# A change to a kernel

A Trainium2 kernel in raw Bass. Each change is traced through the code before it is run; then its result is given, and at the end why.

## The inputs

From the reference program:

~~~python
D_MODEL = 1024
BATCH = 1
SEQ = 512
DEPTH = 2
HEAD_DIM = 64
RET_HEADS = 8
DIL_HEADS = 8
SB_HEADS = D_MODEL // HEAD_DIM
RET_WIDTH = RET_HEADS * HEAD_DIM
DIL_WIDTH = DIL_HEADS * HEAD_DIM
SB_WIDTH = SB_HEADS * HEAD_DIM
HYB_IN = 4 * RET_WIDTH + 3 * DIL_WIDTH
D_FF = 2816
BLOCK = 128
RET_CHUNK = 128
RET_ROPE_THETA = 10000.0
ROPE_THETA = 500000.0
ROPE_DIM = HEAD_DIM // 4
DILATED_PATTERNS = ((128, 1), (512, 4), (2048, 16))
NORM_EPS = 1e-6
GN_EPS = 1e-5
N_EVEN = (DEPTH + 1) // 2
N_ODD = DEPTH // 2
MIX_WIDTH = D_MODEL
POOL_WIDTH = D_MODEL // 2
POOL_WINDOWS = (2, 4, 8, 16)
POOL_GROUPS = len(POOL_WINDOWS)
POOL_GC = POOL_WIDTH // POOL_GROUPS
NSA_HEADS = (MIX_WIDTH - POOL_WIDTH) // HEAD_DIM
KV_GROUPS = 2
HEADS_PER_GROUP = NSA_HEADS // KV_GROUPS
N_BRANCH = 3
CMP_LEN = 32
CMP_STRIDE = 16
SEL_LEN = 64
SEL_TOPN = 16
WINDOW = 512
Q_BLOCK = 128
D_FF_2 = 4 * D_MODEL
ROPE_THETA_2 = 10000.0
EPS = 1e-6
NEG = -1e30
FORCED_SCORE = 1e4
def setup_inputs(seed=0):
    out = dict(first_inputs(seed))
    for name, value in second_inputs(seed + 1).items():
        if name != "x":
            out[name + "_2"] = value
    return out
def setup_inputs(seed=0):
    import zlib
    import numpy as np
    out = dict(_drawn_inputs(seed))
    spreads = {}
    factors = {'ffn1_norm': 3.903,
     'ffn2_norm': 5.185,
     'ret_gn': 6.666,
     'final_norm': 2.67,
     'b_mod_2': 2.736,
     'norm1_2': 6.794,
     'q_norm_2': 8.0,
     'k_norm_2': 8.0}
    for name, (base, spread) in spreads.items():
        noise = np.random.default_rng([zlib.crc32(name.encode()), seed]).standard_normal(out[name].shape)
        drawn = base * np.exp(spread * noise) if base else spread * noise
        out[name] = __import__('jax').numpy.asarray(drawn.astype(out[name].dtype))
    for name, factor in factors.items():
        out[name] = (out[name] * factor).astype(out[name].dtype)
    return out
~~~

## The kernel

This version passes the check below. Parts that the changes do not touch are left out, as marked.

~~~python
from contextlib import ExitStack
import numpy as np
import concourse.bass as bass
from concourse import mybir
P = 128
SEQ = 512
D = 1024
KC = D // P
TB = SEQ // P
HD = 64
DEPTH = 2
D_FF = 2816
D_FF_2 = 4096
RET_W = 512
SLAB = 2048
FF_CHUNKS = D_FF // P
FF2_HALF = D_FF_2 // P // 2
N_CMP, CMP_LEN, CMP_STRIDE = 31, 32, 16
POOL_WINDOWS = (2, 4, 8, 16)
NEG = -1e30
EPS, GN_EPS = 1e-6, 1e-5
# ... lines 22 to 27 left out
CONST_COLS = {}
PARAM_COLS = {}
def layout(table, items):
    at = 0
    for name, width in items:
# ... lines 33 to 46 left out
class Cursor:
    def __init__(self):
        self.slab = 0
        self.proj = 0
# ... lines 51 to 61 left out
        self.rope = 0
# ... lines 63 to 68 left out
        self.attg = 0
        self.yt = 0
# ... lines 71 to 78 stand in the diff
        for i in range(lo, hi):
            step(i, i)
# ... lines 81 to 86 left out
def hybrid_stack_kernel(nc, A, out, stop=None):
    def slab_cols(w, c0, c1):
        return ("cols", w, c0, c1)
    phases = []
# ... lines 91 to 97 left out
    for l in range(L):
        ffn(3 * l, wslice("ffn1_w_in", l), wslice("ffn1_w_out", l))
        phases.append(("norm", 3 * l + 1, None))
        if l % 2 == 0:
            w = A["hyb_w_in"][0]
            def turn(*chunks, of):
                phases.append(("rope", [8 + i for i in chunks]) + of)
            of = ("rot", "cos", "sin")
            phases.append(("projT", w, [0, 256, 512], 8, None))
            turn(0, 1, of=of)
            phases.append(("projT", w, [768], 14, None))
            turn(2, 3, of=of)
            phases.append(("projT", w, [1536], 16, None))
            turn(4, 5, of=of)
# ... lines 112 to 129 stand in the diff
            w = A["sb_w_in"][0]
            for half in range(2):
                o = 512 * half
                phases.append(("projT", w, [o, o + 256, 1024 + o, 1280 + o], 8, HD ** -0.5))
                phases.append(("projV", w, [2048 + o, 2304 + o], 0))
# ... lines 135 to 161 left out
            phases.append(("outp", wslice("w_ff2_2", l), half * FF2_HALF, FF2_HALF // 2, ("mod", l, 5), "act"))
    if stop is not None:
# ... lines 164 to 170 stand in the diff
        place = [16512]
        def sb(name, shape, dt=F32, at=None):
            words = int(np.prod(shape[1:]))
            offset = place[0] if at is None else at
            t = nc.alloc_sbuf_tensor_at(name, shape, dt, offset=offset)
            if at is None:
# ... lines 177 to 182 left out
        w_hi = sb("w_hi", [P, 2, SLAB], F32R)
        w_lo = sb("w_lo", [P, 2, SLAB], F32R)
        h_hi = sb("h_hi", [P, KC, SEQ], F32R)
        h_lo = sb("h_lo", [P, KC, SEQ], F32R)
# ... lines 187 to 192 left out
        nbuf = sb("nbuf", [P, 2, SEQ])
# ... lines 194 to 201 left out
        gates = sb("gates", [P, TB, 24])
        small = sb("small", [P, 64])
        rcol = sb("rcol", [P, TB])
# ... lines 205 to 210 stand in the diff
        w2 = sb("w2", [P, 2, HD])
        hid = sb("hid", [P, 2, 32])
        k_cmp = sb("k_cmp", [P, 2, 32])
        v_cmp = sb("v_cmp", [P, 2, 4 * HD])
        p_cmp = nbuf[:, :, :].rearrange("p a t -> p (a t)").rearrange("p (i h n) -> p i h n", i=TB, h=8)
        assert place[0] <= 229368, place[0]
        ps = ctx.enter_context(nc.psum_tensor("ps", [P, 8, SEQ], F32))
        mod_rows = nc.dram_tensor("mod_rows", (DEPTH * 6, D), F32, kind="Internal").ap()
        def C(name, lo=0, n=None):
            at, width = CONST_COLS[name]
            return consts[:, at + lo:at + (width if n is None else lo + n)]
        def PR(name, i, n=1):
            at, _ = PARAM_COLS[name]
# ... lines 224 to 267 left out
        THREE = ((0, 0), (0, 1), (1, 0))
        def proj_piece_T(pe, e, bank, piece, inc, ks=range(KC), before=None, after=None):
# ... lines 270 to 281 left out
        def keep_warm(pe, bank, n=1):
            for _ in range(n):
                pe.matmul(ps[:, bank], h_hi[:, 0, 0:P], h_hi[:, 0], start=True, stop=True)
# ... lines 285 to 315 left out
        def pe_proj(pe, c, n, kind):
# ... lines 317 to 322 left out
            def step(j, e):
# ... lines 324 to 327 left out
                bank = 4 + 2 * ((q0 + e) % 2)
                if kind == "G":
                    wbuf, hbuf = (w_hi, w_lo), (h_hi, h_lo)
                    for k in range(KC):
                        for m, (a, b) in enumerate(THREE):
                            mm = pe.matmul(ps[0:24, bank], wbuf[a][:, (s0 + e) % 2, k * 256:k * 256 + 24], hbuf[b][:, k],
                                           start=(k == 0 and m == 0), stop=(k == KC - 1 and m == 2))
                    mm.then_inc(s["slab_used"], 1)
# ... lines 336 to 340 left out
                width = 256
                wbuf, hbuf = (w_hi, w_lo), (h_hi, h_lo)
                for t in range(TB):
                    o = ps[:, bank + t // 2, (t % 2) * 256:(t % 2) * 256 + width]
                    for k in range(KC):
                        for m, (a, b) in enumerate(THREE):
                            mm = pe.matmul(o, hbuf[b][:, k, t * P:(t + 1) * P],
                                           wbuf[a][:, (s0 + e) % 2, k * 256:k * 256 + width],
                                           start=(k == 0 and m == 0), stop=(k == KC - 1 and m == 2))
                mm.then_inc(s["slab_used"], 1)
# ... lines 351 to 353 left out
                    step(j, j)
                lo = 2 - q0
# ... lines 356 to 361 stand in the diff
            def products(e, half, d, first, final):
                for m, (a, b) in enumerate(THREE):
                    at = half * D + d * P
                    mm = pe.matmul(ps[:, d], wbuf[a][:, (s0 + e) % 2, at:at + P],
# ... lines 366 to 368 left out
            def begin(j):
                pe.wait_ge(s["w_lo_done"], j + (s0 + 1))
# ... lines 371 to 376 left out
            pe.wait_ge(s["evac_act"], c.proj - 1)
            pe.wait_ge(s["evac_dve"], c.proj - 1)
            for d in early:
                products(0, 0, d, True, False)
            pe.wait_ge(s["evac_act"], c.proj)
            pe.wait_ge(s["evac_dve"], c.proj)
            for d in (last_banks, last_banks + 1):
                products(0, 0, d, True, False)
            for d in range(KC):
                mm = products(0, 1, d, False, False)
            mm.then_inc(s["slab_used"], 1)
            def step(j, e):
                begin(j)
                for half in range(2):
                    for d in range(KC):
                        mm = products(e, half, d, False, False)
                mm.then_inc(s["slab_used"], 1)
            first_then_pairs(pe, 1, n - 1, step)
            begin(n - 1)
            for d in update_order(c):
                products(n - 1, 0, d, False, False)
                mm = products(n - 1, 1, d, False, True)
                mm.then_inc(s["slab_used" if d == update_order(c)[-1] else "bank_done"], 1)
# ... lines 400 to 403 left out
        def beside_proj(eng, c, n, last, step_work, split, a_split=None):
# ... lines 405 to 407 left out
            if a_split is None:
                run_steps(eng, c, n, last, step)
            else:
                first_then_pairs(eng, 0, n - 1, lambda j, e: step(j, e, True))
                a_split(eng, c, 0, 0, n)
                a_split(eng, c, 1, 1, n)
# ... lines 414 to 429 stand in the diff
                              ALU.subtract).then_inc(s["a_lo_done"], 1)
        def beside_outp(eng, c, n, last, split, a_split, begun):
            s0 = c.slab
# ... lines 433 to 436 left out
            def step(j, e, more, ahead):
                eng.wait_ge(s["slab_used"], j + (s0 + 1))
# ... lines 439 to 449 left out
        def pe_rope(pe, c, xs, rot):
            for i, (x, o) in enumerate(xs):
                n = c.rope + i
                if n >= 2:
                    pe.wait_ge(s["rope_sin"], n - 1)
                pe.matmul(o, C(rot), x, start=True, stop=True).then_inc(s["rope_rot"], 1)
            c.rope += len(xs)
# ... lines 457 to 463 stand in the diff
                eng.wait_ge(s["rope_cos"], n + 1)
                eng.wait_ge(s["rope_sin"], n + 1)
                eng.tensor_tensor(x, xc, xs_, ALU.add).then_inc(s["rope_done"], 1)
            c.rope += len(xs)
        def hn_width(x):
            return [(b, min(P, x.shape[-1] - b * P)) for b in range((x.shape[-1] + P - 1) // P)]
        def pe_hn_sum(pe, c, sqs, col):
            c.hnsq += len(sqs)
            pe.wait_ge(s["hn_sq"], c.hnsq)
            for j, x in enumerate(sqs):
                for b, m in hn_width(x):
                    at = col + 8 * j + 2 * b
                    mm = pe.matmul(ps[0:m, 3, at:at + 2], x[:, b * P:b * P + m], C("head_cols"), start=True, stop=True)
            mm.then_inc(s["hn_sum"], 1)
# ... lines 478 to 481 left out
        def dve_hn_factor(eng, c, m, w, col, upto=None, eps=EPS):
            c.hnb += 1
            ms, y, u = (hn_s[0:m, a, 0:w] for a in range(3))
            eng.wait_ge(s["hn_sum"], c.hnb if upto is None else upto)
            link(eng, eng.tensor_scalar(ms, ps[0:m, 3, col:col + w], eps, None, ALU.add), "hn_ms")
            eng.wait_ge(s["hn_rms"], c.hnb)
            link(eng, eng.reciprocal(y, y))
# ... lines 489 to 495 stand in the diff
                at = 8 * j + 2 * b
                mm = pe.matmul(o[:, b * P:b * P + m], r[0:m, at:at + 2].rearrange("p h d -> p (h d)"),
                               C("ident")[0:m, 0:m], start=True, stop=True)
            mm.then_inc(s["hn_bcast"], 1)
        def dve_hn_scale(eng, c, x, o, gain):
            c.hn += 1
            eng.wait_ge(s["hn_bcast"], c.hn)
            eng.scalar_tensor_tensor(x, x, gain, o, ALU.mult, ALU.mult).then_inc(s["hn_done"], 1)
        def att_jobs(spec):
            return [(g, h) for g in range(len(spec["groups"])) for h in range(8)]
        def qk_rows(h):
            return slice((h % 2) * HD, (h % 2) * HD + HD)
        def s_bank(a):
            return ps[:, (0, 1, 7)[a % 3]]
# ... lines 510 to 513 left out
        def pe_attention(pe, c, spec):
# ... lines 515 to 517 left out
            for g, (I, br, first, last) in enumerate(spec["groups"]):
                if last:
                    y_at[8 * g + 7 + 7] = I
            done = 0
            for i in range(n + 9):
                if i < n:
                    g, h = jobs[i]
                    I, br = spec["groups"][g][:2]
# ... lines 526 to 532 stand in the diff
                    I = spec["groups"][g][0]
                    a = c.att + i - 2
                    if a >= 2:
                        pe.wait_ge(s["att_pt"], a - 1)
                    keep_warm(pe, 2 + a % 2, 2)
# ... lines 538 to 542 left out
                if 3 <= i <= n + 2:
                    g, h = jobs[i - 3]
                    I, br = spec["groups"][g][:2]
# ... lines 546 to 549 left out
                    for b in range(I + 1):
                        mm = pe.matmul(ps[:, 4 + ag % 2, h * HD:(h + 1) * HD], scr[:, 4 + a % 2, b * P:(b + 1) * P],
                                       spec["v"](br, h, b), start=(b == 0), stop=(b == I))
                    mm.then_inc(s["att_o"], 1)
# ... lines 554 to 623 left out
        def dve_group(eng, c, spec, g):
# ... lines 625 to 631 left out
                link(eng, eng.tensor_tensor(rec, rec, spec["gate"](I, br), ALU.mult))
# ... lines 633 to 635 left out
            ins = eng.tensor_tensor(dst.rearrange("p (h d) -> p h d", h=8), o,
# ... lines 637 to 644 left out
        def link(eng, ins, also=None):
            name = "dve_chain" if eng is nc.vector or "Vector" in type(eng).__name__ else "act_chain"
            if also is not None:
                name = also
            links[name] = links.get(name, 0) + 1
            ins.then_inc(s[name], 1)
            eng.wait_ge(s[name], links[name])
        @block.sync
        def _(sp):
            c = Cursor()
            sp.dma_start(params[:, :], A["params"]).then_inc(s["in_loaded"], 16)
            def rows(w):
# ... lines 657 to 669 left out
            for pi, ph in enumerate(phases):
                if ph[0] == "proj":
                    kind, w, off = ph[2][0]
                    def fill(dst, j):
# ... lines 674 to 679 left out
                    load(len(ph[2]), fill)
                elif ph[0] == "outp":
                    w, c0, n = ph[1:4]
                    def fill(dst, j):
                        wr = w.rearrange("(k p) n -> k p n", p=P)
                        return [(dst[:, a * D:(a + 1) * D],
# ... lines 686 to 692 stand in the diff
                            return [(d3[:, a * 4:a * 4 + 4, :], rows(ph[1])[:, a * 4:a * 4 + 4, col:col + 256])
                                    for a in range(2)]
                        load(1, fill)
                elif ph[0] == "projG":
                    def fill(dst, j):
# ... lines 698 to 701 left out
                elif ph[0] == "rope" and not decays_asked:
                    decays_asked = True
                    sp.wait_ge(s["x_ready"], KC * sum(q[0] == "outp" for q in phases[:pi]))
                    sp.dma_start(scr[:, 0:8], A["decays"].rearrange("h p t -> p h t")).then_inc(s["dec_loaded"], 16)
                elif ph[0] == "nsa_pre" and ph[2] == 0:
                    l = ph[1]
                    before = phases[:pi]
                    sp.wait_ge(s["x_ready"], KC * sum(q[0] == "outp" or q[2:] == ("final",) for q in before))
                    for g in range(2):
                        rows_g = slice(g * HD, g * HD + HD)
                        sp.dma_start(scr[rows_g, 4:12].rearrange("p a t -> p (a t)").rearrange("p (b l o) -> p b l o", b=2, l=CMP_LEN),
                                     A["cmp_w1_2"][l].rearrange("b (l d) o -> d b l o", d=HD)).then_inc(s["cm_w"], 16)
                        sp.dma_start(w2[rows_g], A["cmp_w2_2"][l].rearrange("b d o -> d b o")).then_inc(s["cm_w"], 16)
                    sp.wait_ge(s["h_lo_done"], KC * sum(q[0] == "norm" and q[2] != "final" for q in before))
                    sp.dma_start(pool_w, A["pool_w_2"][l].rearrange("g c d -> c g d")).then_inc(s["cm_w"], 16)
            sp.wait_ge(s["x_ready"], KC * sum(ph[0] == "outp" or ph[2:] == ("final",) for ph in phases))
# ... lines 718 to 737 stand in the diff
            "v": lambda br, h, b: nsa_v[:, b, br * P + (h // 4) * HD:br * P + (h // 4) * HD + HD],
        }
# ... lines 740 to 745 stand in the diff
        sb_scr = scr[:, :, :].rearrange("p a t -> p (a t)")
        sb_at = {0: 0, 1: SEQ, 3: SEQ + 3 * P, 2: 2 * SEQ}
        def sb_packed(kind, h, J):
            at = (2 * kind + h % 2) * (2 * SEQ + 2 * P) + sb_at[J]
            return sb_scr[:, at:at + SEQ - J * P]
# ... lines 751 to 763 left out
        def windows(kv):
            return scr[:, 2 * kv:2 * kv + 2].rearrange("p a t -> p (a t)")[:, 0:CMP_LEN * N_CMP].rearrange(
# ... lines 766 to 783 stand in the diff
                    split(eng, c.slab + 2, c.slab)
                else:
                    c.late_split = lambda n=c.slab: split(eng, n + 2, n)
                if ph[0] == "projG":
                    if mine == 0:
                        eng.copy(gates_T, ps[0:24, bank]).then_inc(s[name], 1)
                    else:
                        eng.wait_ge(s[name], c.proj)
                        eng.sem_inc(s[name], 1)
# ... lines 793 to 803 stand in the diff
                    eng.wait_ge(s["rstd_done"], c.norm)
                    for b in range(TB):
                        dst, src = evac_projection(ph, i, bank, b // 2)
                        ins = eng.mul(dst[:, b % 2], src[:, b % 2], rcol[:, b:b + 1])
                    ins.then_inc(s[name], 1)
                else:
                    if c.proj:
                        eng.wait_ge(s[name], c.proj)
                    eng.sem_inc(s[name], 1)
                c.slab += 1
                c.proj += 1
        def wait_projections(eng, c):
            eng.wait_ge(s["evac_act"], c.proj)
            eng.wait_ge(s["evac_dve"], c.proj)
        @block.tensor
        def _(pe):
            c = Cursor()
            pe.wait_ge(s["in_loaded"], 32)
            for ph in phases:
# ... lines 823 to 846 left out
                elif ph[0] == "rope":
                    pe.wait_ge(s["evac_dve"], c.proj - 1)
                    pe_rope(pe, c, rope_xs(c, ph[1]), ph[2])
# ... lines 850 to 872 stand in the diff
                        pe.wait_ge(s["ret_copy"], 4)
                        for g in (0, 1):
                            pe.matmul(ps[:, g], C("bones"), act[:, g], start=True, stop=True).then_inc(s["ret_mean"], 1)
                    elif step == 1:
                        pe_hn_sum(pe, c, [nbuf[:, 0], nbuf[:, 1]], 0)
                        pe.wait_ge(s["ret_cen"], 2)
                        for g in (2, 3):
                            pe.matmul(ps[:, g - 2], C("bones"), act[:, g], start=True, stop=True).then_inc(s["ret_mean"], 1)
                    elif step == 2:
# ... lines 882 to 894 stand in the diff
                    pe_attention(pe, c, dil_spec)
                    pe.wait_ge(s["yt_y"], c.yt)
                elif ph[0] == "stick":
                    wait_projections(pe, c)
                    b0, h0 = c.sb, c.sbh
                    def sb_z(h, J):
# ... lines 901 to 903 left out
                        pe.matmul(sb_bank(b)[:, 0:SEQ - J * P], act[qk_rows(h), K0 + h // 2, J * P:(J + 1) * P],
                                  act[qk_rows(h), Q0 + h // 2, J * P:], start=True, stop=True).then_inc(s["sb_z"], 1)
                    def sb_a(h, J):
                        b = b0 + 4 * h + 3 - J
                        W = SEQ - J * P
# ... lines 909 to 911 left out
                        mm = pe.matmul(o[:, 0:W], C("neg_tri"), sp_of(J), start=False, stop=(J == 3),
                                       skip_group_check=True)
                        if J < 3:
                            if J < 2:
                                pe.wait_ge(s["sb_sum"], 2 * (h0 + h) + 2 - J)
                            mm = pe.matmul(o[:, P:W], C("neg_one"), sp_of(3) if J == 2 else sb_tail(J),
                                           start=False, stop=True, skip_group_check=True)
                        mm.then_inc(s["sb_a"], 1)
                    def sb_o(h):
                        pe.wait_ge(s["sb_cut"], b0 + 4 * h + 4)
                        pair = (h0 + h) // 2
                        if h % 2 == 0 and pair >= 2:
                            pe.wait_ge(s["sb_y"], pair - 1)
                        for J in range(TB):
                            mm = pe.matmul(ps[qk_rows(h), 4 + pair % 2, J * P:], head_v[:, J, h * HD:(h + 1) * HD],
# ... lines 927 to 1039 left out
        def _(eng):
# ... lines 1041 to 1046 left out
            for pi, ph in enumerate(phases):
                last = pi == last_slabs
                if ph[0] == "norm":
# ... lines 1050 to 1068 left out
                    if ph[2] not in (None, "final"):
                        for i, k in enumerate(c.order):
                            eng.wait_ge(s["h_full"], KC * (c.hnorms - 6) + i + 1)
                            at = ph[2][0] * 48 + ph[2][1] * KC + k
# ... lines 1073 to 1079 left out
                elif ph[0] == "proj":
                    def work(j, e, bank, split):
                        q = c.proj + e
                        eng.wait_ge(s["slab_used"], j + (c.slab + 1))
                        if split:
                            split()
                        if ph[1] == "swiglu":
                            eng.wait_ge(s["gate_normed"], j + (c.proj - c.relus + 1))
                            eng.activation(stage[:, q % 2, 0:SEQ], stage[:, q % 2, 0:SEQ], ACT.Silu
                                           ).then_inc(s["evac_act"], 1)
                        else:
                            eng.wait_ge(s["evac_dve"], j + (c.proj - 1))
                            eng.activation(stage[:, q % 2].rearrange("p (a t) -> p a t", a=2), ps[:, bank:bank + 2],
                                           ACT.Relu).then_inc(s["evac_act"], 1)
                    n = len(ph[2])
                    c.relus = c.proj - c.swiglus
                    beside_proj(eng, c, n, last, work, split_hi, a_split_hi)
# ... lines 1097 to 1102 stand in the diff
                    if c.pending_split and phases[pi + 1:] and phases[pi + 1][0] == "proj":
                        c.pending_split()
                        c.pending_split = None
                elif ph[0] in ("projT", "projV", "projG"):
# ... lines 1107 to 1112 stand in the diff
                        eng.activation(act[:, 16:20], act[:, 16:20], ACT.Silu).then_inc(s["ret_gate"], 1)
                    if step in (1, 2):
                        act_hn_root(eng, c, P, 16)
                    if step in (0, 1):
                        if step == 1:
                            eng.wait_ge(s["hn_sum"], 1)
                        for i in range(2):
                            g = 2 * step + i
                            eng.wait_ge(s["ret_cen"], g + 1)
                            eng.activation(nbuf[:, i], act[:, g], ACT.Square).then_inc(s["hn_sq"], 1)
# ... lines 1123 to 1128 left out
                elif ph[0] == "stick":
# ... lines 1130 to 1132 left out
                    def sb_abs(i):
                        b, W = b0 + i, SEQ - (3 - i % 4) * P
# ... lines 1135 to 1138 left out
                    def sb_exp(i):
                        b, W = b0 + i, SEQ - (3 - i % 4) * P
                        eng.wait_ge(s["sb_abs"], b + 1)
                        eng.activation(sb_u(b, W), sb_u(b, W), ACT.Exp, scale=-1.0).then_inc(s["sb_e"], 1)
                    def sb_ln(i):
                        b, W = b0 + i, SEQ - (3 - i % 4) * P
# ... lines 1145 to 1222 left out
        def _(eng):
# ... lines 1224 to 1226 left out
            for g in range(DEPTH * 6):
# ... lines 1228 to 1253 left out
                if part == 5:
# ... lines 1255 to 1259 left out
                    for half in range(2):
                        scale = mods[:, l * 48 + (3 * half + 1) * KC:l * 48 + (3 * half + 2) * KC]
                        eng.tensor_scalar(gmod[:, l, half], scale, 1.0, None, ALU.add).then_inc(s["gmod_one"], 1)
                        eng.wait_ge(s["gmod_one"], 2 * l + half + 1)
                        ins = eng.tensor_tensor(gmod[:, l, half], gmod[:, l, half],
                                                PR("norms", (7 + 2 * l + half) * KC, KC), ALU.mult)
# ... lines 1266 to 1268 left out
            n_sum = n_tail = 0
            for pi, ph in enumerate(phases):
                if ph[0] != "nsa":
                    continue
                l = ph[1]
                n_proj = sum(slabs_of(q) for q in phases[:pi] if q[0] in ("proj", "projT", "projV", "projG")) - 1
                eng.wait_ge(s["evac_act"], n_proj)
                eng.wait_ge(s["evac_dve"], n_proj)
                for g, win in enumerate(POOL_WINDOWS):
                    u = act[:, 8 + g]
                    cur, span = u, 1
                    for a in range(g + 1):
                        nxt = sums[a % 2]
                        eng.tensor_copy(nxt[:, 0:span], cur[:, 0:span]).then_inc(s["pl_sum"], 1)
# ... lines 1283 to 1290 left out
                    eng.tensor_scalar(mean[:, 16:], cur[:, 16:], 1.0 / win, None, ALU.mult).then_inc(s["pl_tail"], 1)
                    n_tail += 2
                    eng.wait_ge(s["pl_tail"], n_tail)
                    eng.tensor_tensor(u, mean, u, ALU.subtract).then_inc(s["pl_x"], 1)
                    eng.wait_ge(s["pl_x"], 4 * l + g + 1)
        @block.vector
        def _(eng):
# ... lines 1298 to 1301 left out
            for pi, ph in enumerate(phases):
                last = pi == last_slabs
# ... lines 1304 to 1368 left out
                elif ph[0] == "proj":
                    def work(j, e, bank, split):
                        q = c.proj + e
                        st = stage[:, q % 2]
                        if ph[1] == "swiglu":
                            eng.wait_ge(s["slab_used"], j + (c.slab + 1))
                            eng.tensor_tensor(st[:, 0:SEQ], ps[:, bank], rstd[:, :], ALU.mult).then_inc(s["gate_normed"], 1)
                            eng.tensor_tensor(st[:, SEQ:], ps[:, bank + 1], rstd[:, :], ALU.mult).then_inc(s["up_normed"], 1)
# ... lines 1377 to 1379 left out
                            eng.wait_ge(s["evac_act"], j + (c.proj + 1))
                            dst = act[:, bass.ds(j, 1), :].rearrange("p a t -> p (a t)")
                            eng.tensor_tensor(dst, st[:, 0:SEQ], st[:, SEQ:], ALU.mult).then_inc(s["evac_dve"], 1)
                        else:
                            if split:
                                split()
                            eng.wait_ge(s["evac_act"], j + (c.proj + 1))
                            dst = act[:, bass.ds(j * 2, 2), :]
                            st = st.rearrange("p (a t) -> p a t", a=2)
                            eng.tensor_tensor(dst, st, st, ALU.mult).then_inc(s["evac_dve"], 1)
# ... lines 1390 to 1393 left out
                    beside_proj(eng, c, n, last, work, split_lo, a_split_lo)
                    if ph[1] == "swiglu":
                        c.swiglus += n
# ... lines 1397 to 1402 stand in the diff
                    def update(i, ph=ph, order=c.order, base=base, slabs=c.slab):
                        d = order[i]
                        if ph[4][0] in ("half", "one"):
                            g = 0.5 if ph[4][0] == "half" else 1.0
                        else:
                            at = ph[4][1] * 48 + ph[4][2] * KC + d
# ... lines 1409 to 1411 left out
                        else:
                            eng.wait_ge(s["slab_used"], slabs)
# ... lines 1414 to 1426 left out
                elif ph[0] == "rope":
                    eng.wait_ge(s["evac_dve"], c.proj)
                    dve_rope(eng, c, rope_xs(c, ph[1]), ph[3], ph[4], rope_tmp)
                elif ph[0] == "retention":
                    wait_projections(eng, c)
                    eng.wait_ge(s["dec_loaded"], 16)
# ... lines 1433 to 1448 stand in the diff
                    step = ph[1]
# ... lines 1450 to 1452 left out
                    def scale(g, bank):
                        dve_hn_scale(eng, c, act[:, g], ps[:, bank], PR("ret_gn", g))
                        eng.wait_ge(s["hn_done"], c.hn)
                        eng.wait_ge(s["ret_gate"], 1)
                        eng.tensor_tensor(act[:, g], act[:, g], act[:, 16 + g], ALU.mult).then_inc(s["ret_y"], 1)
# ... lines 1458 to 1555 left out
                elif ph[0] == "nsa_pre":
                    l, step = ph[1:]
                    tmp = scr[:, 4:8]
                    if step == 0:
                        wait_projections(eng, c)
                        for kv in range(2):
                            src = act[:, 16 + 3 * kv].rearrange("p (n j) -> p j n", j=CMP_STRIDE)
                            for a in range(2):
                                pe_ = PR("pe", (2 * l + kv) * CMP_LEN + a * CMP_STRIDE, CMP_STRIDE)
                                ins = eng.tensor_tensor(windows(kv)[:, a * CMP_STRIDE:(a + 1) * CMP_STRIDE],
# ... lines 1566 to 1605 left out
        at, width = CONST_COLS[name]
# ... lines 1607 to 1700 left out
~~~

## The check

Each version is built for the chip and then run in the instruction-level simulator with its race detector on. The run must end, and the outputs must be finite and agree with the reference within bounds. A version can fail by a data race, a semaphore race, a deadlock, NaN or inf, wrong values, a read of memory that it has not written, or a refusal by the build. The simulator fills memory that was never written with NaN and refuses most reads of bytes that still belong to an earlier tile.

## Change 1, to the kernel above

~~~diff
--- before.py
+++ after.py
@@ -71,8 +71,7 @@
         self.sb = 0
         self.sbh = 0
         self.pool = 0
-        self.cmp = 0
-        self.cmpb = 0
+        self.second = 0
 def first_then_pairs(eng, lo, hi, step):
     pairs = (hi - lo) // 2
     if pairs < 2:
@@ -112,18 +111,14 @@
             phases.append(("projT", w, [1792], 18, None))
             turn(6, 7, of=of)
             phases.append(("projV", w, [1024, 1280], 0))
-            phases.append(("retention",))
-            of = ("rot_dil", "cos_dil", "sin_dil")
-            for i in range(3):
-                phases.append(("projT", w, [2048 + 256 * i], 8 + 2 * i, None))
-                phases.append(("group_norm", i))
-            phases.append(("projT", w, [2816], 14, None))
+            phases.append(("retention", w, [2048 + 256 * i for i in range(4)]))
+            phases.append(("group_norm", 0))
+            phases.append(("projV", w, [3072], 0))
+            phases.append(("group_norm", 1))
+            phases.append(("projV", w, [3328], 1))
+            phases.append(("group_norm", 2))
             phases.append(("group_norm", 3))
-            turn(0, 1, of=of)
-            phases.append(("projV", w, [3072], 0))
-            turn(2, 3, 4, of=of)
-            phases.append(("projV", w, [3328], 1))
-            turn(5, 6, 7, of=of)
+            turn(3, 7, of=("rot_dil", "cos_dil", "sin_dil"))
             phases.append(("dilated",))
             phases.append(("outp", A["hyb_w_out"][0], 0, KC // 2, ("one",), "mix"))
         else:
@@ -164,7 +159,7 @@
         phases = phases[:stop]
     def slabs_of(ph):
         return {"proj": lambda: len(ph[2]), "outp": lambda: ph[3], "projT": lambda: len(ph[2]),
-                "projV": lambda: len(ph[2]), "projG": lambda: 1}.get(ph[0], lambda: 0)()
+                "projV": lambda: len(ph[2]), "projG": lambda: 1, "retention": lambda: len(ph[2])}.get(ph[0], lambda: 0)()
     N_SLABS = sum(slabs_of(ph) for ph in phases)
     last_slabs = max(i for i, ph in enumerate(phases) if slabs_of(ph))
     with ExitStack() as ctx:
@@ -205,6 +200,7 @@
         scr = sb("scr", [P, 12, SEQ], F32, at=scr_at)
         hn_s = sb("hn_s", [P, 3, 16])
         hn_r = act[:, 4:6].rearrange("p a t -> p (a t)").rearrange("p (w d) -> p w d", d=HD)
+        gn_r = scr[:, 0:2].rearrange("p a t -> p (a t)").rearrange("p (w d) -> p w d", d=HD)
         hn_rk = act[:, 6].rearrange("p (w d) -> p w d", d=HD)
         cm_s = sb("cm_s", [P, 2, 32])
         pool_w = rstd[:, :].rearrange("p (g d) -> p g d", g=4)
@@ -356,6 +352,27 @@
             first_then_pairs(pe, lo, n, step)
             c.slab += n
             c.proj += n
+        def dense_T(pe, c, n):
+            for _ in range(n):
+                pe.wait_ge(s["w_lo_done"], c.slab + 1)
+                pe.wait_ge(s["evac_act"], c.proj - 1)
+                pe.wait_ge(s["evac_dve"], c.proj - 1)
+                bank = 4 + 2 * (c.proj % 2)
+                wbuf, hbuf = (w_hi, w_lo), (h_hi, h_lo)
+                for piece in range(2):
+                    for k in range(KC):
+                        at = k * 256 + piece * P
+                        for m, (a, b) in enumerate(THREE):
+                            mm = pe.matmul(ps[:, bank + piece], wbuf[a][:, c.slab % 2, at:at + P], hbuf[b][:, k],
+                                           start=(k == 0 and m == 0), stop=(k == KC - 1 and m == 2))
+                            if piece == 1 and k == KC - 1 and m == 2:
+                                mm.then_inc(s["slab_used"], 1)
+                                c.slab += 1
+                                c.proj += 1
+                            yield
+        def advance(fill, n):
+            for _ in range(n):
+                next(fill, None)
         def pe_outp(pe, c, n):
             s0, r0 = c.slab, c.outp
             wbuf, abuf = (w_hi, w_lo), (a_hi, a_lo)
@@ -414,16 +431,21 @@
                 step(n - 1, n - 1, not last)
             c.slab += n
             c.proj += n
+        def a_chunks(c, j):
+            if not isinstance(j, int):
+                return act[:, bass.ds(j * 2, 2), :]
+            at = 2 * j + (c.second if j >= 2 else 0)
+            return act[:, at:at + 2, :]
         def a_split_hi(eng, c, j, e, ahead=0):
             if not isinstance(j, int) or j >= 2:
                 eng.wait_ge(s["slab_used"], j + (c.slab - 1))
-            src = act[:, bass.ds(j * 2, 2), :] if not isinstance(j, int) else act[:, 2 * j:2 * j + 2, :]
+            src = a_chunks(c, j)
             if ahead:
                 eng.wait_ge(s["evac_dve"], c.proj + 4)
             eng.copy(a_hi[:, (c.outp + e) % 2].rearrange("p (a t) -> p a t", a=2), src).then_inc(s["a_hi_done"], 1)
         def a_split_lo(eng, c, j, e, ahead=0):
             eng.wait_ge(s["a_hi_done"], j + (c.outp + 1))
-            src = act[:, bass.ds(j * 2, 2), :] if not isinstance(j, int) else act[:, 2 * j:2 * j + 2, :]
+            src = a_chunks(c, j)
             r = (c.outp + e) % 2
             eng.tensor_tensor(a_lo[:, r].rearrange("p (a t) -> p a t", a=2), src,
                               a_hi[:, r].bitcast(F32).rearrange("p (a t) -> p a t", a=2),
@@ -457,7 +479,10 @@
         def dve_rope(eng, c, xs, cos, sin, tmp):
             for i, (x, o) in enumerate(xs):
                 n, width = c.rope + i, x.shape[-1]
-                xc, xs_ = tmp[:, n % 2, 0:width], tmp[:, 2 + n % 2, 0:width]
+                deep = tmp.shape[1] == 4
+                xc, xs_ = tmp[:, n % 2 if deep else 0, 0:width], tmp[:, 2 + n % 2 if deep else 1, 0:width]
+                if n and not deep:
+                    eng.wait_ge(s["rope_done"], n)
                 eng.tensor_tensor(xc, x, C(cos, 0, width), ALU.mult).then_inc(s["rope_cos"], 1)
                 eng.wait_ge(s["rope_rot"], n + 1)
                 eng.tensor_tensor(xs_, o, C(sin, 0, width), ALU.mult).then_inc(s["rope_sin"], 1)
@@ -489,7 +514,8 @@
             link(eng, eng.tensor_tensor(u, ms, y, ALU.mult))
             link(eng, eng.tensor_tensor(u, u, y, ALU.mult))
             link(eng, eng.tensor_scalar(u, u, -0.5, 1.5, ALU.mult, ALU.add))
-            link(eng, eng.tensor_tensor((hn_r if m == P else hn_rk)[0:m, 0:w], y.unsqueeze(2).to_broadcast([m, w, HD]),
+            r = gn_r if eps == GN_EPS else hn_r if m == P else hn_rk
+            link(eng, eng.tensor_tensor(r[0:m, 0:w], y.unsqueeze(2).to_broadcast([m, w, HD]),
                                         u.unsqueeze(2).to_broadcast([m, w, HD]), ALU.mult), "hn_chain")
         def pe_hn_bcast(pe, c, x, o, r, j):
             for b, m in hn_width(x):
@@ -526,7 +552,7 @@
                     a = c.att + i
                     if a >= 3:
                         pe.wait_ge(s["att_max"], a - 2)
-                    pe.matmul(s_bank(a)[:, 0:(I + 1) * P], act[qk_rows(h), spec["q"] + h // 2, I * P:(I + 1) * P],
+                    pe.matmul(s_bank(a)[:, 0:(I + 1) * P], spec["q"](h)[:, I * P:(I + 1) * P],
                               spec["k"](br, h)[:, 0:(I + 1) * P], start=True, stop=True).then_inc(s["att_s"], 1)
                 if 2 <= i <= n + 1:
                     g, h = jobs[i - 2]
@@ -686,7 +712,7 @@
                                  wr[bass.ds(j * 2 + (c0 + a), 1), :, :].rearrange("k p n -> p (k n)"))
                                 for a in range(2)]
                     load(n, fill)
-                elif ph[0] in ("projT", "projV"):
+                elif ph[0] in ("projT", "projV", "retention"):
                     for col in ph[2]:
                         def fill(dst, j):
                             d3 = dst.rearrange("p (k n) -> p k n", n=256)
@@ -718,20 +744,23 @@
             sp.dma_start(out, xT[:, :, :]).then_inc(s["stored"], 16)
             sp.wait_ge(s["stored"], 16)
         Q0, K0 = 8, 12
+        DIL_AT = (8, 12, 9, 13, 10, 14, 11, 15)
         ret_v = act[:, 4:8]
         head_v = act[:, 16:20]
         nsa_v = act[:, 20:22].rearrange("p a t -> p (a t)").rearrange("p (b n) -> p b n", b=TB)
         dil_spec = {
-            "groups": [(I, 0, True, True) for I in range(TB)], "q": Q0, "y": 4, "mask": "mask_dil", "gate": None,
+            "groups": [(I, 0, True, True) for I in range(TB)], "y": 16, "mask": "mask_dil", "gate": None,
             "spare": act[:, 20],
-            "k": lambda br, h: act[qk_rows(h), K0 + h // 2],
-            "v": lambda br, h, b: head_v[:, b, h * HD:(h + 1) * HD],
+            "q": lambda h: act[qk_rows(h), DIL_AT[h // 2]],
+            "k": lambda br, h: act[qk_rows(h), DIL_AT[4 + h // 2]],
+            "v": lambda br, h, b: ret_v[:, b, h * HD:(h + 1) * HD],
         }
         def nsa_k(br, h):
             straight = h % 2 == h // 4
             return act[qk_rows(h), (17 + br) if straight else (16 + 3 * br)]
         nsa_spec = {
-            "groups": [(I, br, False, br == 1) for I in range(TB) for br in range(2)], "q": 12, "y": 4,
+            "groups": [(I, br, False, br == 1) for I in range(TB) for br in range(2)], "y": 4,
+            "q": lambda h: act[qk_rows(h), 12 + h // 2],
             "mask": "mask_causal", "spare": act[:, 3],
             "gate": lambda I, br: gates[:, I].rearrange("p (h b) -> p h b", b=3)[:, :, br + 1],
             "k": nsa_k,
@@ -740,6 +769,9 @@
         gates_T = act[0:24, 7]
         def rope_xs(c, chunks):
             return [(act[:, ch], ps[:, (c.rope + i) % 2]) for i, ch in enumerate(chunks)]
+        def slab_rope(c, j):
+            bank = 4 + 2 * ((c.proj - 1) % 2)
+            return [(act[:, 8 + j + 4 * a], ps[:, bank + a]) for a in range(2)]
         def cmp_values(g):
             return ps[0:N_CMP, 2, 128:128 + HD] if g == 0 else ps[0:N_CMP, 3, 64:64 + HD]
         rope_tmp = scr[:, 8:12]
@@ -766,18 +798,20 @@
                 "p (l n) -> p l n", n=N_CMP)
         def evac_projection(ph, i, bank, mine):
             src = ps[:, bank + mine]
+            if ph[0] == "retention":
+                return act[:, 8 + i + 4 * mine], src
             if ph[0] == "projT":
                 return act[:, ph[3] + 2 * i + mine], src
             src = src.rearrange("p (a n) -> p a n", a=2)
             two = slice(2 * mine, 2 * mine + 2)
             if ph[2][0] == 1536:
                 return nsa_v[:, two], src
-            v = ret_v if ph[2][0] == 1024 else head_v
+            v = ret_v if ph[2][0] in (1024, 3072, 3328) else head_v
             i += ph[3]
             return v[:, two, 256 * i:256 * i + 256], src
         STEPS = ("rope", "group_norm", "nsa_pre")
-        def beside_projection(eng, c, ph, last, split, mine, name, next_ph=None):
-            for i in range(len(ph[2])):
+        def beside_projection(eng, c, ph, last, split, mine, name, next_ph=None, only=None):
+            for i in range(len(ph[2])) if only is None else [only]:
                 eng.wait_ge(s["slab_used"], c.slab + 1)
                 bank = 4 + 2 * (c.proj % 2)
                 if mine == 0 or i < len(ph[2]) - 1 or next_ph not in STEPS:
@@ -793,11 +827,11 @@
                 elif not c.deferred:
                     dst, src = evac_projection(ph, i, bank, mine)
                     (eng.copy if mine == 0 else eng.tensor_copy)(dst, src).then_inc(s[name], 1)
-                elif ph[0] == "projT" and mine == 1:
+                elif ph[0] in ("projT", "retention") and mine == 1:
                     eng.wait_ge(s["rstd_done"], c.norm)
                     for piece in range(2):
                         dst, src = evac_projection(ph, i, bank, piece)
-                        scale = ph[4] if ph[4] is not None and i < 2 else 1.0
+                        scale = ph[4] if ph[0] == "projT" and ph[4] is not None and i < 2 else 1.0
                         ins = eng.scalar_tensor_tensor(dst, src, scale, rstd[:, :], ALU.mult, ALU.mult)
                     ins.then_inc(s[name], 1)
                 elif ph[0] == "projV" and mine == 0:
@@ -850,23 +884,32 @@
                 elif ph[0] == "retention":
                     wait_projections(pe, c)
                     pe.wait_ge(s["rope_done"], c.rope)
-                    for i in range(33):
-                        if i < 32:
-                            h, J = i // 4, i % 4
-                            if i >= 2:
-                                pe.wait_ge(s["ret_p"], i - 1)
-                            keep_warm(pe, 2 + i % 2, 1)
-                            pe.matmul(ps[:, 2 + i % 2, 0:SEQ - J * P], act[qk_rows(h), K0 + h // 2, J * P:(J + 1) * P],
-                                      act[qk_rows(h), Q0 + h // 2, J * P:], start=True, stop=True
-                                      ).then_inc(s["ret_s"], 1)
+                    fill = dense_T(pe, c, len(ph[2]))
+                    for i in range(17):
+                        if i < 16:
+                            pair, J = i // 4, i % 4
+                            for o in range(2):
+                                if i:
+                                    pe.wait_ge(s["ret_p"], 2 * i - 1 + o)
+                                rows = qk_rows(o)
+                                pe.matmul(ps[:, 2 + o, 0:SEQ - J * P], act[rows, K0 + pair, J * P:(J + 1) * P],
+                                          act[rows, Q0 + pair, J * P:], start=True, stop=True).then_inc(s["ret_s"], 1)
+                            if J == 3 and pair:
+                                pe.wait_ge(s["rope_sin"], c.rope)
+                            advance(fill, 12)
+                            if J == 2 and pair:
+                                pe.wait_ge(s["evac_dve"], c.proj)
+                                pe_rope(pe, c, slab_rope(c, pair - 1), "rot_dil")
                         if i:
-                            h, J = (i - 1) // 4, (i - 1) % 4
-                            pe.wait_ge(s["ret_p"], i)
-                            if J == 0 and h % 2 == 0 and h >= 4:
-                                pe.wait_ge(s["ret_copy"], h // 2 - 1)
-                            pe.matmul(ps[qk_rows(h), (h // 2) % 2, J * P:], ret_v[:, J, h * HD:(h + 1) * HD],
-                                      scr[:, 8 + (i - 1) % 2, 0:SEQ - J * P], start=(J == 0), stop=(J == 3)
-                                      ).then_inc(s["ret_o"], 1)
+                            pair, J = (i - 1) // 4, (i - 1) % 4
+                            if J == 0 and pair >= 2:
+                                pe.wait_ge(s["ret_copy"], pair - 1)
+                            for o in range(2):
+                                h = 2 * pair + o
+                                pe.wait_ge(s["ret_p"], 2 * i - 1 + o)
+                                pe.matmul(ps[qk_rows(o), pair % 2, J * P:], ret_v[:, J, h * HD:(h + 1) * HD],
+                                          scr[:, 8 + 2 * ((i - 1) % 2) + o, 0:SEQ - J * P], start=(J == 0), stop=(J == 3)
+                                          ).then_inc(s["ret_o"], 1)
                 elif ph[0] == "group_norm":
                     step = ph[1]
                     if step == 0:
@@ -882,13 +925,13 @@
                         pe.wait_ge(s["ret_cen"], 4)
                         pe.wait_ge(s["hn_chain"], 1)
                         for g in (0, 1):
-                            pe_hn_bcast(pe, c, act[:, g], ps[:, g], hn_r, g)
+                            pe_hn_bcast(pe, c, act[:, g], ps[:, g], gn_r, g)
                         pe_hn_sum(pe, c, [nbuf[:, 0], nbuf[:, 1]], 0)
                     elif step == 3:
                         pe.wait_ge(s["hn_chain"], 2)
                         pe.wait_ge(s["hn_done"], 2)
                         for g in (0, 1):
-                            pe_hn_bcast(pe, c, act[:, 2 + g], ps[:, 2 + g], hn_r, g)
+                            pe_hn_bcast(pe, c, act[:, 2 + g], ps[:, 2 + g], gn_r, g)
                 elif ph[0] == "dilated":
                     wait_projections(pe, c)
                     pe.wait_ge(s["rope_done"], c.rope)
@@ -1097,6 +1140,7 @@
                     if ph[1] == "swiglu":
                         c.swiglus += n
                 elif ph[0] == "outp":
+                    c.second = 12 if phases[pi - 1][0] == "dilated" else 0
                     beside_outp(eng, c, ph[3], last, split_hi, a_split_hi, ph[5] == "act")
                     c.order = update_order(c)
                     c.outs += 1
@@ -1107,6 +1151,8 @@
                     beside_projection(eng, c, ph, last, split_hi, 0, "evac_act")
                 elif ph[0] == "retention":
                     wait_projections(eng, c)
+                    for j in range(4):
+                        beside_projection(eng, c, ph, last, split_hi, 0, "evac_act", None, j)
                 elif ph[0] == "group_norm":
                     step = ph[1]
                     if step == 2:
@@ -1397,6 +1443,7 @@
                 elif ph[0] == "outp":
                     if ph[4][0] == "mod":
                         eng.wait_ge(s["gmod_done"], ph[4][1] + 1)
+                    c.second = 12 if phases[pi - 1][0] == "dilated" else 0
                     beside_outp(eng, c, ph[3], last, split_lo, a_split_lo, ph[5] == "act")
                     c.order = update_order(c)
                     base = (KC - 1) * sum(q[0] == "outp" for q in phases[:pi])
@@ -1433,16 +1480,23 @@
                     def gn_copy(g):
                         eng.wait_ge(s["ret_o"], 8 * (g + 1))
                         eng.tensor_copy(act[:, g], ps[:, g % 2]).then_inc(s["ret_copy"], 1)
-                    for i in range(32):
-                        h, J = i // 4, i % 4
+                    for i in range(16):
+                        pair, J = i // 4, i % 4
                         W = SEQ - J * P
-                        eng.wait_ge(s["ret_s"], i + 1)
-                        if i >= 2:
-                            eng.wait_ge(s["ret_o"], i - 1)
-                        eng.tensor_tensor(scr[:, 8 + i % 2, 0:W], ps[:, 2 + i % 2, 0:W], scr[:, h, 0:W], ALU.mult
-                                          ).then_inc(s["ret_p"], 1)
-                        if i >= 9 and i % 8 == 1:
-                            gn_copy(i // 8 - 1)
+                        for o in range(2):
+                            eng.wait_ge(s["ret_s"], 2 * i + 1 + o)
+                            if i >= 2:
+                                eng.wait_ge(s["ret_o"], 2 * (i - 2) + 1 + o)
+                            eng.tensor_tensor(scr[:, 8 + 2 * (i % 2) + o, 0:W], ps[:, 2 + o, 0:W],
+                                              scr[:, 2 * pair + o, 0:W], ALU.mult).then_inc(s["ret_p"], 1)
+                        if J == 0 and pair:
+                            beside_projection(eng, c, ph, last, split_lo, 1, "evac_dve", None, pair - 1)
+                        if J == 1 and pair:
+                            gn_copy(pair - 1)
+                        if J == 2 and pair:
+                            eng.wait_ge(s["evac_dve"], c.proj)
+                            dve_rope(eng, c, slab_rope(c, pair - 1), "cos_dil", "sin_dil", nbuf)
+                    beside_projection(eng, c, ph, last, split_lo, 1, "evac_dve", None, 3)
                     gn_copy(3)
                     eng.wait_ge(s["ret_copy"], 4)
                 elif ph[0] == "group_norm":
~~~

### Trace

1. The hunks in order.
 - Cursor: `cmp` and `cmpb` go, `second` comes.
 - Phase list: `retention` carries four 256-column slabs. `group_norm` 0..3 interleave with projV 3072 and 3328. One rope phase on chunks 11 and 15 remains.
 - `slabs_of` learns `retention`.
 - `gn_r` = scr[0:2].
 - `dense_T` and `advance`: banks 4..7, `slab_used`, `c.slab`, `c.proj`.
 - `a_chunks` shifts chunks for outp by `c.second`.
 - `dve_rope` gains a shallow temporary.
 - `dve_hn_factor` picks `gn_r`.
 - The attention `q` becomes a function.
 - SP loads retention slabs.
 - Dilated layout: `DIL_AT`, v in act[4:8], y in act[16:20].
 - `slab_rope`, `evac_projection` and `beside_projection` (`only`) change.
 - The PE, ACT and DVE retention loops change: banks 0..3, `ret_s`, `ret_p`, `ret_o`, `ret_copy`.

2. Layout. Slab j (columns 2048+256j) puts piece 0 in act[8+j] and piece 1 in act[12+j]. Queries are slabs 0 and 1: 8, 12, 9, 13. Keys are slabs 2 and 3: 10, 14, 11, 15. `DIL_AT = (8, 12, 9, 13, 10, 14, 11, 15)` agrees.

3. Filler count. One slab is 2·8·3 = 48 yields; `advance(fill, 12)` runs 16 times, giving 192 = 4 slabs. The 48th matmul raises `c.proj` before its yield, so slab p-1 is complete before trip i = 4p.
 - First slab: `w_lo_done` and both evac waits are already due.
 - Slab 2 starts at i=8 and needs `evac_dve` at base+1. DVE supplies it at i=4.
 - Its `w_lo` split comes from the same call, since `next_ph` None is not in `STEPS`. No cycle appears.

4. Score semaphores. At i=1, o=0 PE waits `ret_p` ≥ 1, the read of bank 2 from trip 0. At i=15, o=1 it waits 30 = 2·14+2. DVE waits `ret_o` ≥ 2(i-2)+1+o before reusing scr[8+2(i%2)+o]; at i=2 that is 1 and 2. The two heads accumulate in partitions 0-63 and 64-127 of one bank. By the Trainium skill on PSUM, a first matmul clears bits only in the quadrants it writes, so the interleaved starts leave each other's sums intact.

5. Does DVE overwrite live Q or K? At i=4 it writes act[8] and act[12] after `ret_s` ≥ 10. PE issued pair 0's eight score matmuls earlier, and matmuls complete in program order. Pair 0's reads are over. At i=12 the same holds for act[10] and act[14], with `ret_s` ≥ 26. This takes the deferred path, where DVE evacuates both pieces; where `c.deferred` is set is left out. Slab 3 follows the loop.

6. Copies. `gn_copy(0)` at i=5 waits `ret_o` ≥ 8, reached in PE trip 4. Pair 2 starts bank 0 at i=9 after `ret_copy` ≥ 1. `gn_copy(3)` waits 32, the full count.

7. Rope inside. At i=6 PE waits `evac_dve` ≥ base+1 and writes the two banks of slab 0 while the filler is in the other pair. At i=7 it waits `rope_sin` ≥ `c.rope`, before slab 2 reuses those banks at i=8. DVE has the same `c.proj` at J==2. With shape[1] == 2 the temporaries are nbuf[0] and nbuf[1], and n=9 waits `rope_done` ≥ 9, raised by n=8. Counts run 8..13, leaving 14 and 15 for `turn(3, 7)`: act[11], act[15], banks 0 and 1, freed by `hn_done` ≥ 2 in step 3.

8. Group norm. `gn_r` is [P,16,64], as `hn_r` was. The decays it covers are last read by DVE at i=15, and DVE's `ret_o` wait in `gn_copy(3)` covers that read, since PE waits `ret_p` before those matmuls. ret_v is overwritten by projV 3072 only after `slab_used` from matmuls behind the last retention matmul. The eps argument at the caller, and how `late_split` is called in group_norm 0 and 3, are left out.

9. Output. y in act[16:20] replaces the gates, whose last reader is `ret_y` before the final rope. Outp with four slabs takes j=0,1 from 0..3 and j=2,3 from 16..19 through `second` = 12. For other outps `second` is 0. The loop in `beside_outp` is partly left out; ints are expected for so short a run.

10. Who else counts slabs? `N_SLABS` and `last_slabs` use `slabs_of(ph)` over all phases. The pool-sum block, outside the diff, reads:
 `n_proj = sum(slabs_of(q) for q in phases[:pi] if q[0] in ("proj", "projT", "projV", "projG")) - 1`
 `eng.wait_ge(s["evac_act"], n_proj)`, and the same for `evac_dve`.
 Before, the four dilated Q/K slabs were `projT` and counted. Now they sit under `"retention"`, which this filter drops. Yet each still raises both evac semaphores: `beside_projection(... "evac_act", None, j)` four times on ACT, and `"evac_dve"` four times on DVE. The real count is unchanged; the threshold is 4 too low for every `nsa` phase after the hybrid layer.

11. Does the slack matter? The NSA layer's slabs can be counted from its buffers: act[8:12] 2, act[12:16] 2, act[16:20] 2, `nsa_v` 1, gates 1, in all 8. The old wait passed after 7 of them, the new one after 3. The block then reads `u = act[:, 8 + g]`, g = 0..3, and later writes it: `eng.tensor_tensor(u, mean, u, ALU.subtract)`. Its own waits (`pl_sum`, `pl_tail`, `pl_x`) concern only its own work, so no other printed line orders it after ACT's and DVE's evacuations.

12. Would 3 of 8 cover act[8:12]? Only if the pool slabs lead. The phase order of that layer is left out. `nsa_pre` is in `STEPS`, and its step 0 waits projections and reads act[16] and act[19], which suggests that the compression chunks come first and the pool slabs later. Then the new threshold is met before act[8:12] is evacuated. The `sums` scratch is also used four evacuations earlier; its address is left out.

13. The removed `cmp` and `cmpb` have no printed user. DRAM, SBUF and operand rules raise nothing: every new PSUM access is by PE, ACT or DVE.

14. Weighing. The retention interleaving closes at each point traced; its riskiest write, act[8+j], is closed by the `ret_s` wait. The stale filter in `n_proj` stays open: the pool engine can read and rewrite act[8:12] with nothing ordering it after the evacuating engines. A data race is the forecast, with a pass possible if the pool slabs lead and the scratch is private.

Verdict before the run: it fails with a data race (chance of passing: 35 in 100).

### Result

The version failed with a data race.

~~~text
RaceCondition: Single-core race (core 0)
WRITE(act_55) without proper synchronization with prior op READ(act_55) which is Pool instruction #357, but this WRITE is only synchronized with Pool instructions through #178.
Prior Instruction I-16075 :  PL TensorCopy wait:S[pl_x]>=1 out=[dt.float32@m_in_61_set:[[2048, 128], [1, 1]]] in=[dt.float32@act_55_set+4608:[[11264, 128], [1, 1]]]  update:S[pl_sum]++1
Current Instruction I-18470 : DVE TensorCopy wait:S[slab_used]>=172 out=[dt.float32@act_55_set+4608:[[11264, 128], [1, 512]]] in=[dt.float32@ps_set+3584:[[4096, 128], [1, 512]]]  update:S[evac_dve]++1
~~~

## Trying a fix

Step 10 found it: `n_proj` drops the four slabs under `"retention"`. The Pool TensorCopy, instruction 357, reads act at byte 4608, too early against the DVE evacuation behind `slab_used` ≥ 172, which knows Pool only through 178. The filter must count `"retention"` again.

~~~diff
--- before.py
+++ after.py
@@ -1318,5 +1318,5 @@
                     continue
                 l = ph[1]
-                n_proj = sum(slabs_of(q) for q in phases[:pi] if q[0] in ("proj", "projT", "projV", "projG")) - 1
+                n_proj = sum(slabs_of(q) for q in phases[:pi] if q[0] in ("proj", "projT", "projV", "projG", "retention")) - 1
                 eng.wait_ge(s["evac_act"], n_proj)
                 eng.wait_ge(s["evac_dve"], n_proj)
~~~

With `"retention"` in the filter, `n_proj` again equals the number of evacuations before `nsa` less one, as in the version that passed, so Pool waits for act[8:12] to be written. The threshold is within the count that both engines reach, since each raises its count once per projection or retention slab. The remaining risk is a second fault hidden behind the first, likely in left-out lines that count phases, or in the retention and dilated layout. Chance of passing: 77 in 100.

The patched version passed the check.

The run confirms the cause and forecast; the patched version was not run on a chip. The patch cures the fault and keeps the whole change. That the one slab left uncounted is not a slab of act[8:12] rests on a phase order that is left out; the restored threshold is the one that the passing version used. In the same line `q[0] != "outp"` would count the same slabs. One slip: "reads act at byte 4608". The dump's row is 11264 = 22·512, so the offset counts float32 elements: 9·512, `act[:, 9]`.

## Why change 1 failed

On a semaphore that only one engine raises, in order and by 1 each time, and that nothing lowers, a wait threshold must count the needed increment and every increment ordered before it; the rule follows from the code's own counting. Before the change the four slabs were `projT`, which the filter names, so the threshold matched. By the Trainium skill's architecture page, engines are ordered only through semaphores. A chip could therefore sum old contents, and DVE's copy and Pool's in-place `subtract` could land in either order (not run).

The trace in hindsight. The forecast was right, and by the real cause: steps 10 and 11 decided it.

One detail of step 8 is false, without effect on the verdict. `gn_r` covers scr[0:2], the decays of heads 0 and 1, which the DVE loop reads as `scr[:, 2 * pair + o, 0:W]` only in pair 0, so their last read is at i=3, not i=15.

Step 12 rested on a left-out phase order and inferred it from `STEPS`; step 11's total of 8 NSA slabs was likewise inferred from buffers. The result settles the doubt that the pool slabs might lead far enough: `act[:, 9]` was not yet evacuated. The `deferred` setting in step 5, and the eps and `late_split` calls in step 8, were unseen. The patched version keeps that retention interleaving and met no error in the check.

To carry over. When work that raises a shared semaphore moves under a new phase name, search the whole kernel for thresholds that filter phases by name, including blocks on other engines outside the diff, and recount each one.
